# A change to a kernel

A Trainium2 kernel in Tile. Each change is traced through the code before it is run; then its result is given, and at the end why.

## The inputs

From the reference program:

~~~python
D_MODEL = 1024
BATCH = 1
SEQ = 512
DEPTH = 1
HEAD_DIM = 64
SB_HEADS = 8
SW_HEADS = 8
SW_KV_HEADS = 2
SW_GROUP = SW_HEADS // SW_KV_HEADS
WINDOW = 128
BLOCK = 128
D_FF = 4 * D_MODEL
PLE_DIM = 256
N_BUCKETS = 32
MAX_DISTANCE = 128
EPS = 1e-6
SB_W = SB_HEADS * HEAD_DIM
SW_QW = SW_HEADS * HEAD_DIM
SW_KVW = SW_KV_HEADS * HEAD_DIM
IN_COLS = 3 * SB_W + SW_QW + 2 * SW_KVW + 2 * D_MODEL
kernel_name = "stick_breaking_swa_sink_hybrid_block"
_first_inputs = setup_inputs
_narrow_inputs = setup_inputs
_drawn_inputs = setup_inputs
def setup_inputs(seed: int = 0) -> dict:
    key = jax.random.key(seed)
    ks = jax.random.split(key, 20)
    f32 = jnp.float32
    def nrm(k, shape, fan_in):
        return jax.random.normal(k, shape, f32) * (fan_in ** -0.5)
    return {
        "x": jax.random.normal(ks[0], (BATCH, SEQ, D_MODEL), f32),
        "p": jax.random.normal(ks[1], (DEPTH, BATCH, SEQ, PLE_DIM), f32),
        "w_in": nrm(ks[2], (DEPTH, D_MODEL, IN_COLS), D_MODEL),
        "w_up_a": nrm(ks[3], (DEPTH, SB_W, D_MODEL), SB_W),
        "w_up_b": nrm(ks[4], (DEPTH, SW_QW, D_MODEL), SW_QW),
        "w_o": nrm(ks[5], (DEPTH, D_MODEL, D_MODEL), D_MODEL),
        "w_ff1": nrm(ks[6], (DEPTH, D_MODEL, D_FF), D_MODEL),
        "w_ff2": nrm(ks[7], (DEPTH, D_FF, D_MODEL), D_FF),
        "w_pe": nrm(ks[8], (DEPTH, PLE_DIM, D_MODEL), PLE_DIM),
        "w_pg": nrm(ks[9], (DEPTH, D_MODEL, D_MODEL), D_MODEL),
        "g_mix": 1.0 + 0.01 * jax.random.normal(ks[10], (DEPTH, D_MODEL), f32),
        "g_mlp": 1.0 + 0.01 * jax.random.normal(ks[11], (DEPTH, D_MODEL), f32),
        "g_pe": 1.0 + 0.01 * jax.random.normal(ks[12], (DEPTH, D_MODEL), f32),
        "g_final": 1.0 + 0.01 * jax.random.normal(ks[13], (D_MODEL,), f32),
        "sinks": 0.5 * jax.random.normal(ks[14], (DEPTH, SW_HEADS), f32),
        "rel_bias": 0.5 * jax.random.normal(ks[15], (N_BUCKETS, SW_HEADS), f32),
    }
def setup_inputs(seed=0):
    import zlib
    import numpy as np
    out = dict(_first_inputs(seed))
    spreads = {}
    factors = {}
    for name, (base, spread) in spreads.items():
        noise = np.random.default_rng([zlib.crc32(name.encode()), seed]).standard_normal(out[name].shape)
        drawn = base * np.exp(spread * noise) if base else spread * noise
        out[name] = __import__('jax').numpy.asarray(drawn.astype(out[name].dtype))
    for name, factor in factors.items():
        out[name] = (out[name] * factor).astype(out[name].dtype)
    return out
def setup_inputs(seed=0):
    out = dict(_narrow_inputs(seed))
    wider = {'g_mix': 12.0, 'g_mlp': 7.61, 'g_pe': 12.0, 'g_final': 6.2, 'sinks': 12.0}
    for name, times in wider.items():
        mean = out[name].mean()
        out[name] = (mean + times * (out[name] - mean)).astype(out[name].dtype)
    return out
def setup_inputs(seed=0):
    import zlib
    import numpy as np
    out = dict(_drawn_inputs(seed))
    spreads = {}
    factors = {'g_pe': 3.916}
    for name, (base, spread) in spreads.items():
        noise = np.random.default_rng([zlib.crc32(name.encode()), seed]).standard_normal(out[name].shape)
        drawn = base * np.exp(spread * noise) if base else spread * noise
        out[name] = __import__('jax').numpy.asarray(drawn.astype(out[name].dtype))
    for name, factor in factors.items():
        out[name] = (out[name] * factor).astype(out[name].dtype)
    return out
~~~

## The kernel

This version passes the check below.

~~~python
import math
from contextlib import ExitStack
import numpy as np
import concourse.bass as bass
import concourse.tile as tile
from concourse import mybir
from concourse.masks import make_identity
from concourse._compat import with_exitstack
F32 = mybir.dt.float32
F32R = mybir.dt.float32r
I32 = mybir.dt.int32
AF = mybir.ActivationFunctionType
ALU = mybir.AluOpType
P = 128
S = 512
D = 1024
HD = 64
DFF = 4096
PLE = 256
NT = S // P
KD = D // P
U = 1024
EPS = 1e-6
NEG = -1.0e30
QS = HD ** -0.5
N_BUCKETS = 32
MAX_DISTANCE = 128
WARM = 12
FIRST = 3
FOUR = ("p", "p", "z", "z")
QA, KA, VA, QB, KB, VB, GA, GB = 0, 512, 1024, 1536, 2048, 2176, 2304, 3328
SB_OFF = {3: 0, 2: 512, 0: 896, 1: 1024}
SB_W = 1280
@with_exitstack
def trunk(ctx, tc, xT_in, pT_in, w_in, w_up_a, w_up_b, w_o, w_ff1, w_ff2, w_pe, w_pg, g_final, pack, scratch, out):
    nc = tc.nc
    cpool = ctx.enter_context(tc.tile_pool(name="cpool", bufs=1))
    wpool = ctx.enter_context(tc.tile_pool(name="wpool", bufs=1))
    spool = ctx.enter_context(tc.tile_pool(name="spool", bufs=1))
    bpool = ctx.enter_context(tc.tile_pool(name="bpool", bufs=2))
    apool = ctx.enter_context(tc.tile_pool(name="apool", bufs=4))
    tpool = ctx.enter_context(tc.tile_pool(name="tpool", bufs=4))
    pspool = ctx.enter_context(tc.tile_pool(name="pspool", bufs=1, space=bass.MemoryType.PSUM))
    slots = {"h": 16, "x": 8, "a": 8, "qk": 12, "w": 12, "t": 4}
    banks = {"p": 3, "z": 2, "at": 2, "o": 1}
    every = ["p", "p", "p", "z", "z", "at", "at", "o"]
    def f32(ap):
        return ap.bitcast(F32)
    def slot(name, tag, dt=F32):
        return spool.tile([P, S], dt, tag=tag, name=name, bufs=slots[tag])
    def pair(name, tag):
        return slot(name + "h", tag, F32R), slot(name + "l", tag, F32R)
    def big(name, i):
        return bpool.tile([P, 2048], F32R, tag=f"big{i}", name=name, bufs=2)
    def small(name, n):
        return tpool.tile([P, n], F32, tag=f"t{n}", name=name)
    def bank(name, tag="p"):
        return pspool.tile([P, S], F32, tag=tag, name=name, bufs=banks[tag])
    def split(hi, lo, src, g=None):
        if g is None:
            nc.scalar.copy(hi, src)
            nc.vector.tensor_tensor(lo, src, f32(hi), op=ALU.subtract)
        else:
            nc.scalar.activation(hi, src, AF.Copy, scale=g)
            nc.vector.scalar_tensor_tensor(lo, src, g, f32(hi), op0=ALU.mult, op1=ALU.subtract)
    count = [0]
    def unit(src, n, dest=None):
        count[0] += 1
        i = count[0]
        raw = wpool.tile([P, U], F32, tag="raw", name=f"wr{i}", bufs=4)
        nc.sync.dma_start(raw, src)
        hi, lo = dest or [wpool.tile([P, U], F32R, tag=f"w{e}", name=f"w{e}{i}", bufs=3) for e in ("hi", "lo")]
        split(hi, lo, raw)
        return [b.rearrange("p (k c) -> p k c", c=n) for b in (hi, lo)]
    def mm3(ps, ahi, alo, bhi, blo, start, stop):
        nc.tensor.matmul(ps, ahi, bhi, start=start, stop=False)
        nc.tensor.matmul(ps, ahi, blo, start=False, stop=False)
        nc.tensor.matmul(ps, alo, bhi, start=False, stop=stop)
    def columns(ps, w, acts, c=0, start=True, stop=True):
        whi, wlo = w
        n = len(acts)
        for k, (hi, lo) in enumerate(acts):
            mm3(ps, whi[:, k, c:c + P], wlo[:, k, c:c + P], hi, lo, start and k == 0, stop and k == n - 1)
    def rsqrt(name, v, n):
        y = small(name + "y", n)
        t = small(name + "t", n)
        w = small(name + "w", n)
        ts, tt = nc.vector.tensor_scalar, nc.vector.tensor_tensor
        def residue():
            if n == 1:
                nc.vector.scalar_tensor_tensor(w, y, v, y, op0=ALU.mult, op1=ALU.mult)
            else:
                tt(w, y, y, op=ALU.mult)
                tt(w, w, v, op=ALU.mult)
        ts(y.bitcast(I32), v.bitcast(I32), -0.5, 0x5F1FFFF9, op0=ALU.mult, op1=ALU.add)
        residue()
        ts(t, w, -0.703952253, 0.703952253 * 2.38924456, op0=ALU.mult, op1=ALU.add)
        tt(y, y, t, op=ALU.mult)
        residue()
        ts(t, w, 0.375, -1.25, op0=ALU.mult, op1=ALU.add)
        if n == 1:
            ts(t, t, w, 1.875, op0=ALU.mult, op1=ALU.add)
        else:
            tt(t, t, w, op=ALU.mult)
            ts(t, t, 1.875, None, op0=ALU.add)
        tt(y, y, t, op=ALU.mult)
        return y
    def rsqrt_mean(name, ss, n):
        v = small(name + "v", n)
        nc.vector.tensor_scalar(v, ss, 1.0 / D, EPS, op0=ALU.mult, op1=ALU.add)
        return rsqrt(name, v, n)
    ident = cpool.tile([P, P], F32, name="ident")
    ones = cpool.tile([P, P], F32, name="ones")
    nc.vector.memset(ones, 1.0)
    warm = small("warm", 1)
    nc.scalar.activation(warm, ones[:, 0:1], AF.Exp)
    wps = bank("warm", "o")
    for i in range(WARM):
        nc.tensor.matmul(wps[:, :P], ones, ones, start=True, stop=True)
    pk = cpool.tile([P, 168], F32, name="pk")
    nc.scalar.dma_start(pk, pack)
    sink = pk[:, 24:32]
    def gcol(i, k):
        return pk[:, 8 * i + k:8 * i + k + 1]
    make_identity(nc, ident)
    def row_bcast(name, r):
        d = slot(name + "d", "t")
        for t in range(NT):
            nc.vector.tensor_scalar(d[:, t * P:(t + 1) * P], ident, r[:, t:t + 1], None, op0=ALU.mult)
        ps = bank(name + "ps", "o")
        nc.tensor.matmul(ps, ones, d, start=True, stop=True)
        rb = cpool.tile([P, S], F32, tag="rb", name=name)
        nc.vector.tensor_copy(rb, ps)
        return rb
    def mean_rsqrt(name, accs):
        ps = bank(name + "ss", "o")
        for t in range(NT):
            for i, acc in enumerate(accs):
                nc.tensor.matmul(ps[:, 2 * t:2 * t + 1], acc[:, t * P:(t + 1) * P], ones[:, 0:1],
                                 start=(i == 0), stop=(i == len(accs) - 1))
        return rsqrt_mean(name, ps.rearrange("p (a b) -> p a b", b=2)[:, 0:4, 0], 4)
    xk = [slot(f"xk{k}", "x") for k in range(KD)]
    h1 = [pair(f"h1_{k}", "h") for k in range(KD)]
    with tc.manual_schedule(engines={mybir.EngineType.Activation, mybir.EngineType.DVE}):
        wk = unit(w_in[0], P)
        for k in range(KD):
            if k == FIRST:
                wv = unit(w_in[1], P)
            nc.sync.dma_start(xk[k], xT_in[k * P:(k + 1) * P, :])
            split(*h1[k], xk[k], gcol(0, k))
        wq0 = unit(w_in[2], P)
        sq = []
        for k in range(KD):
            sq.append(slot(f"s1sq{k}", "w"))
            nc.scalar.activation(sq[k], xk[k], AF.Square)
            if k % 4:
                e = nc.gpsimd if k < 4 else nc.vector
                e.tensor_tensor(sq[k // 4 * 4], sq[k // 4 * 4], sq[k], op=ALU.add)
        wq1 = unit(w_in[3], P)
        r1 = cpool.tile([P, 4], F32, name="r1")
        nc.vector.tensor_copy(r1, mean_rsqrt("r1", [sq[0], sq[4]]))
        rb = row_bcast("rb1", r1)
    kps = bank("kb")
    columns(kps, wk, h1)
    vps = bank("vb")
    columns(vps, wv, h1)
    qps = []
    for i in range(4):
        qps.append(bank(f"qb{i}", ("p", "z", "z", "at")[i]))
        columns(qps[i], (wq0, wq1)[i] if i < 2 else unit(w_in[2 + i], P), h1)
    bps = bank("bps", "o")
    nc.tensor.matmul(bps[:8, :P], pk[:N_BUCKETS, 160:168], pk[:N_BUCKETS, 32:160], start=True, stop=True)
    cvec = slot("cvec", "w")[:8]
    nc.gpsimd.memset(cvec, NEG)
    nc.vector.tensor_copy(cvec[:, P - 1:2 * P - 1], bps[:8, :P])
    nc.gpsimd.dma_start(scratch, cvec)
    hank = []
    for i in range(4):
        h = slot(f"hank{i}", "a").rearrange("p (a b) -> p a b", a=2)
        nc.gpsimd.dma_start(h, bass.AP(scratch.tensor, scratch.offset + 2 * i * S, [[1, P], [S, 2], [1, 256]]))
        hank.append(h)
    def scaled(t, ps, row):
        nc.vector.tensor_tensor(t, ps, row, op=ALU.mult)
        return t
    def q_stack(name, ps, tag):
        t = scaled(slot(name + "t", "t"), ps, rb)
        e = slot(name + "e", tag, F32R)
        o = slot(name + "o", tag, F32R)
        nc.scalar.mul(e[0:64], t[0:64], QS)
        nc.scalar.mul(o[64:128], t[64:128], QS)
        nc.vector.scalar_tensor_tensor(e[64:128], t[0:64], QS, f32(e[0:64]), op0=ALU.mult, op1=ALU.subtract)
        nc.vector.scalar_tensor_tensor(o[0:64], t[64:128], QS, f32(o[64:128]), op0=ALU.mult, op1=ALU.subtract)
        return e, o
    def k_dup(name, ps, tag):
        t = scaled(slot(name + "t", "t"), ps, rb)
        e = slot(name + "e", tag, F32R)
        o = slot(name + "o", tag, F32R)
        nc.scalar.copy(e[0:64], t[0:64])
        nc.scalar.copy(o[64:128], t[64:128])
        nc.scalar.copy(e[64:128], t[0:64])
        nc.scalar.copy(o[0:64], t[64:128])
        return t, e, o
    t, kbe, kbo = k_dup("kb", kps, "a")
    kle = slot("kble", "a", F32R)
    klo = slot("kblo", "a", F32R)
    for a, b in ((0, 64), (64, 128)):
        nc.vector.tensor_tensor(kle[a:b], t[0:64], f32(kbe[0:64]), op=ALU.subtract)
        nc.vector.tensor_tensor(klo[a:b], t[64:128], f32(kbo[64:128]), op=ALU.subtract)
    kb_hi, kb_lo = (kbe, kbo), (kle, klo)
    t = scaled(slot("vbt", "t"), vps, rb)
    ps = bank("vbT", "o")
    for i in range(NT):
        nc.tensor.transpose(ps[:, i * P:(i + 1) * P], t[:, i * P:(i + 1) * P], ident)
    ps = ps.rearrange("p (s c) -> p s c", s=NT)
    vb = cpool.tile([P, NT, 2, 2, HD], F32R, tag="vb", name="vb")
    for kv in range(2):
        src = ps[:, :, kv * HD:(kv + 1) * HD]
        split(vb[:, :, kv, kv, :], vb[:, :, kv, 1 - kv, :], src)
    qb = []
    for i in range(4):
        qb += q_stack(f"qb{i}", qps[i], "x")
    va2 = [big(f"va{i}", 0).rearrange("p (s a b c d) -> p s a b c d", s=2, a=4, b=2, c=2) for i in range(2)]
    va = [va2[t // 2][:, t % 2] for t in range(NT)]
    ob_hi = big("ob_hi", 1)
    ob_lo = big("ob_lo", 1)
    def sliding(n):
        nk = 256 if n else 128
        per = S // nk
        k0 = (n - 1) * P if n else 0
        m = small(f"m{n}", 8)
        acc = small(f"acc{n}", 8)
        e_of = {}
        for kv in range(2):
            s = apool.tile([P, SB_W], F32, tag="sb", name=f"s{n}_{kv}")
            for h0 in range(4 * kv, 4 * kv + 4, per):
                ps = bank(f"z{n}_{h0}", "z")
                for h in range(h0, h0 + per):
                    c = (h - h0) * nk
                    lhs = qb[h][:, n * P:(n + 1) * P]
                    nc.tensor.matmul(ps[:, c:c + nk], lhs, kb_hi[kv][:, k0:k0 + nk], start=True, stop=False)
                    nc.tensor.matmul(ps[:, c:c + nk], lhs, kb_lo[kv][:, k0:k0 + nk], start=False, stop=True)
                for h in range(h0, h0 + per):
                    c = (h - h0) * nk
                    e_of[h] = s[:, (h % 4) * nk:(h % 4 + 1) * nk]
                    nc.vector.tensor_tensor_reduce(
                        e_of[h], ps[:, c:c + nk], hank[h // 2][:, h % 2, nk - 1::-1], 1.0, sink[:, h:h + 1],
                        ALU.add, ALU.max, accum_out=m[:, h:h + 1])
        neg = small(f"neg{n}", 8)
        nc.vector.tensor_scalar(neg, m, -1.0, None, op0=ALU.mult)
        es = small(f"es{n}", 8)
        nc.vector.tensor_tensor(es, sink, neg, op=ALU.add)
        nc.scalar.activation(es, es, AF.Exp)
        for h in range(8):
            nc.scalar.activation(e_of[h], e_of[h], AF.Exp, bias=neg[:, h:h + 1], accum_out=acc[:, h:h + 1])
        nc.vector.tensor_tensor(acc, acc, es, op=ALU.add)
        rd = small(f"rd{n}", 8)
        nc.vector.reciprocal(rd, acc)
        for h in range(8):
            nc.scalar.mul(e_of[h], e_of[h], rd[:, h:h + 1])
        ob32 = slot(f"ob32_{n}", "w")
        for kv in range(2):
            po = bank(f"o{n}_{kv}", "o")
            nb = nk // P
            for b in range(nb):
                pt = bank(f"pt{n}_{kv}_{b}", "at")
                for g in range(4):
                    nc.tensor.transpose(pt[:, g * P:(g + 1) * P], e_of[kv * 4 + g][:, b * P:(b + 1) * P], ident)
                hi, lo = pair(f"pT{n}_{kv}_{b}", "w")
                split(hi, lo, pt)
                lhs = vb[:, n - nb + 1 + b, kv, :, :]
                nc.tensor.matmul(po, lhs, hi, start=(b == 0), stop=False)
                nc.tensor.matmul(po, lhs, lo, start=False, stop=(b == nb - 1))
            a, o = kv * HD, (1 - kv) * HD
            tmp = slot(f"otmp{n}_{kv}", "w")
            nc.scalar.copy(tmp[a:a + HD], po[o:o + HD])
            nc.vector.tensor_tensor(ob32[a:a + HD], po[a:a + HD], tmp[a:a + HD], op=ALU.add)
        v = ob32.rearrange("p (g t) -> p g t", g=4)
        dst = [b.rearrange("p (g t) -> p g t", g=4)[:, :, n * P:(n + 1) * P] for b in (ob_hi, ob_lo)]
        split(*dst, v)
    ob = [(ob_hi[:, g * S:(g + 1) * S], ob_lo[:, g * S:(g + 1) * S]) for g in range(4)]
    def values():
        for c in range(2):
            w = [unit(w_in[6 + 2 * c + i], 256) for i in range(2)]
            ps = [bank(f"va{c}{i}") for i in range(2)]
            for t in range(NT):
                cols = slice(t * P, (t + 1) * P)
                dst = ps[t // 2][:, t % 2 * 256:(t % 2 + 1) * 256]
                for k in range(KD):
                    whi, wlo = [b[:, k % 4, :] for b in w[k // 4]]
                    hi, lo = h1[k]
                    mm3(dst, hi[:, cols], lo[:, cols], whi, wlo, k == 0, k == KD - 1)
            for t in range(NT):
                src = ps[t // 2][:, t % 2 * 256:(t % 2 + 1) * 256].rearrange("p (a b d) -> p a b d", a=2, b=2)
                dst = va[t][:, 2 * c:2 * c + 2]
                for par in range(2):
                    split(dst[:, :, par, par, :], dst[:, :, par, 1 - par, :], src[:, :, par, :], r1[:, t:t + 1])
    qk = {}
    def project(pr):
        ps = bank(f"qa{pr}")
        columns(ps, unit(w_in[10 + 2 * pr], P), h1)
        q2 = q_stack(f"qa{pr}", ps, "qk")
        ps = bank(f"ka{pr}")
        columns(ps, unit(w_in[11 + 2 * pr], P), h1)
        t, *k2 = k_dup(f"ka{pr}", ps, "qk")
        kl = [slot(f"ka{pr}l{par}", "qk", F32R) for par in range(2)]
        for par in range(2):
            a = par * HD
            for b in (0, HD):
                nc.vector.tensor_tensor(kl[par][b:b + HD], t[a:a + HD], f32(k2[par][a:a + HD]), op=ALU.subtract)
        qk[pr] = (q2, k2, kl)
    oa = []
    def breaking(pr):
        q2, k2, kl = qk[pr]
        o32 = slot(f"oa32_{pr}", "w")
        for par in range(2):
            h = 2 * pr + par
            a, o = par * HD, (1 - par) * HD
            q, k, kb = q2[par], k2[par], kl[par]
            beta = apool.tile([P, SB_W], F32, tag="sb", name=f"beta{h}")
            keep = apool.tile([P, SB_W], F32, tag="sb", name=f"keep{h}")
            for tiles in ((3,), (2, 0), (1,)):
                ps = bank(f"sz{h}_{tiles[0]}", "z")
                c = 0
                for i in tiles:
                    w = P * (i + 1)
                    cols = slice(i * P, (i + 1) * P)
                    nc.tensor.matmul(ps[:, c:c + w], q[:, cols], k[:, :w], start=True, stop=False)
                    nc.tensor.matmul(ps[:, c:c + w], q[:, cols], kb[:, :w], start=False, stop=True)
                    c += w
                c0 = SB_OFF[tiles[0]]
                nc.scalar.activation(keep[:, c0:c0 + c], ps[:, :c], AF.Sigmoid, scale=-1.0)
                nc.scalar.activation(beta[:, c0:c0 + c], ps[:, :c], AF.Sigmoid)
            for tl, fill in ((keep, 1.0), (beta, 0.0)):
                three = bass.AP(tl.tensor, tl[:, 384:512].offset, [list(tl.ap[0]), [384, 3], [1, P]])
                nc.gpsimd.affine_select(out=three, in_=three, pattern=[[0, 3], [-1, P]], compare_op=ALU.is_gt,
                                        fill=fill, base=0, channel_multiplier=1)
                one = tl[:, 896:1024]
                nc.gpsimd.affine_select(out=one, in_=one, pattern=[[-1, P]], compare_op=ALU.is_gt,
                                        fill=fill, base=0, channel_multiplier=1)
            for i in range(NT):
                c0, w = SB_OFF[i], P * (i + 1)
                rev = keep[:, c0:c0 + w][:, ::-1]
                nc.vector.tensor_tensor_scan(rev, rev, rev, 1.0, op0=ALU.mult, op1=ALU.min)
            nc.vector.tensor_tensor(beta[:, :SB_W - 1], beta[:, :SB_W - 1], keep[:, 1:], op=ALU.mult)
            po = bank(f"so{h}", "o")
            at = {}
            for group in ((0,), (1, 3), (2,)):
                pt = bank(f"at{h}_{group[0]}", "at")
                hi, lo = pair(f"aT{h}_{group[0]}", "w")
                c = 0
                for j in group:
                    at[j] = (hi, lo, c)
                    for i in range(j, NT):
                        c0 = SB_OFF[i] + j * P
                        nc.tensor.transpose(pt[:, c:c + P], beta[:, c0:c0 + P], ident)
                        c += P
                split(hi[:, :c], lo[:, :c], pt[:, :c])
            for j in range(NT):
                hi, lo, c = at[j]
                w = S - j * P
                lhs = va[j][:, pr, par, :, :]
                nc.tensor.matmul(po[:, j * P:], lhs, hi[:, c:c + w], start=(j == 0), stop=False)
                nc.tensor.matmul(po[:, j * P:], lhs, lo[:, c:c + w], start=False, stop=(j == NT - 1))
            tmp = slot(f"satmp{h}", "w")
            nc.scalar.copy(tmp[a:a + HD], po[o:o + HD])
            nc.vector.tensor_tensor(o32[a:a + HD], po[a:a + HD], tmp[a:a + HD], op=ALU.add)
        o2 = pair(f"oa{pr}", "a")
        split(*o2, o32)
        oa.append(o2)
    gate = {}
    def gates(name, i):
        for m in (2 * i, 2 * i + 1):
            ps = bank(f"{name}g{m}")
            columns(ps, unit(w_in[(18 if name == "a" else 26) + m], P), h1)
            g = scaled(slot(f"{name}t{m}", "x" if name == "b" else "t"), ps, rb)
            nc.scalar.activation(g, g, AF.Sigmoid)
            gate[name, m] = g
    def outputs(name, i):
        w = unit((w_up_a if name == "a" else w_up_b)[i], 256)
        for j in range(2):
            m = 2 * i + j
            g = gate[name, m]
            ps = bank(f"{name}y{m}")
            columns(ps, w, oa if name == "a" else ob, j * P)
            nc.vector.tensor_tensor(g, g, ps, op=ALU.mult)
    sliding(0)
    sliding(1)
    sliding(2)
    values()
    project(0)
    sliding(3)
    breaking(0)
    for pr in range(1, 4):
        project(pr)
        breaking(pr)
    for i in range(4):
        gates("b", i)
    for i in range(4):
        outputs("b", i)
    merged = []
    mg = []
    for i in range(4):
        if i % 2 == 0:
            mg.append([big(f"mg{i}{e}", i // 2) for e in range(2)])
        if i == 0:
            gates("a", 0)
            gates("a", 1)
        elif i > 1:
            gates("a", i)
        outputs("a", i)
        for j in range(2):
            m = 2 * i + j
            g = gate["a", m]
            nc.vector.tensor_tensor(g, g, gate["b", m], op=ALU.add)
            merged.append([b[:, (m % 4) * S:(m % 4 + 1) * S] for b in mg[-1]])
            split(*merged[m], g)
    pT = []
    for k in range(2):
        t = slot(f"pt{k}", "t")
        nc.sync.dma_start(t, pT_in[k * P:(k + 1) * P, :])
        pT.append(pair(f"pT{k}", "w"))
        split(*pT[k], t)
    pe = [[slot(f"pe{t}{j}", "a") for j in range(2)] for t in range(NT)]
    def embed(j):
        whi, wlo = unit(w_pe[j], S)
        ps = [bank(f"pe{j}_{t}", FOUR[t]) for t in range(NT)]
        for k in range(2):
            for t in range(NT):
                cols = slice(t * P, (t + 1) * P)
                mm3(ps[t], pT[k][0][:, cols], pT[k][1][:, cols], whi[:, k, :], wlo[:, k, :], k == 0, k == 1)
        for t in range(NT):
            nc.scalar.copy(pe[t][j], ps[t])
    xT = [slot(f"x1_{m}", "x") for m in range(KD)]
    h2 = []
    sq = []
    for m in range(KD):
        if m in (2, 4):
            embed(m // 2 - 1)
        nc.sync.dma_start(xT[m], xT_in[m * P:(m + 1) * P, :])
        ps = bank(f"wo{m}")
        columns(ps, unit(w_o[m], P), merged)
        nc.vector.tensor_tensor(xT[m], xT[m], ps, op=ALU.add)
        h2.append(pair(f"h2_{m}", "h"))
        split(*h2[m], xT[m], gcol(1, m))
        sq.append(slot(f"s2sq{m}", "w"))
        nc.scalar.activation(sq[m], xT[m], AF.Square)
        if m:
            nc.gpsimd.tensor_tensor(sq[0], sq[0], sq[m], op=ALU.add)
    rb2 = row_bcast("rb2", mean_rsqrt("r2", [sq[0]]))
    for f in range(2):
        u = []
        ub = [big(f"ub{f}_{i}", i // 2) for i in range(4)]
        for m in range(16):
            ps = bank(f"f{f}_{m}", every[m % 8])
            columns(ps, unit(w_ff1[16 * f + m], P), h2)
            t = scaled(slot(f"ft{f}_{m}", "t"), ps, rb2)
            nc.vector.scalar_tensor_tensor(t, t, 0.0, t, op0=ALU.max, op1=ALU.mult)
            if m < 8:
                u.append(pair(f"u{f}_{m}", "qk" if m < 6 else "w"))
            else:
                i = m - 8
                u.append([ub[2 * (i // 4) + e][:, (i % 4) * S:(i % 4 + 1) * S] for e in range(2)])
            split(*u[-1], t)
        for m in range(KD):
            ps = bank(f"y{f}_{m}", every[m % 8])
            for kk in range(2):
                columns(ps, unit(w_ff2[(f * KD + m) * 2 + kk], P), u[8 * kk:8 * kk + 8], 0, kk == 0, kk == 1)
            nc.vector.tensor_tensor(xT[m], xT[m], ps, op=ALU.add)
    h3 = []
    for m in range(KD):
        h3.append(pair(f"h3_{m}", "h"))
        split(*h3[m], xT[m], gcol(2, m))
    gf = cpool.tile([P, D], F32, tag="vb", name="gf")
    nc.sync.dma_start(gf, bass.AP(g_final.tensor, g_final.offset, [[0, P], [1, D]]))
    x2 = [apool.tile([P, D], F32, tag="sb", name=f"x2_{t}") for t in range(NT)]
    ss = small("ss3", 4)
    for j in range(2):
        for t in range(NT):
            ps = bank(f"x2p{t}{j}", "at")
            for k in range(4):
                nc.tensor.transpose(ps[:, k * P:(k + 1) * P], xT[4 * j + k][:, t * P:(t + 1) * P], ident)
            nc.vector.tensor_copy(x2[t][:, j * S:(j + 1) * S], ps)
    for t in range(NT):
        junk = bpool.tile([P, D], F32, tag="big0", name=f"junc{t}")
        nc.scalar.activation(junk, x2[t], AF.Square, accum_out=ss[:, t:t + 1])
    r3 = rsqrt_mean("r3", ss, 4)
    sums = [small(f"ssd{t}", 3) for t in range(NT)]
    def injected(t, ps, c0, n, part):
        cols = slice(c0, c0 + n)
        g = slot(f"pgs{t}_{part}", "t")[:, :n]
        nc.scalar.activation(g, ps, AF.Sigmoid, scale=r3[:, t:t + 1])
        nc.vector.tensor_tensor(g, g, pe[t][c0 // S][:, c0 % S:c0 % S + n], op=ALU.mult)
        dst = x2[t][:, cols]
        nc.vector.tensor_tensor(dst, dst, g, op=ALU.add)
        if t < NT - 1:
            nc.scalar.activation(g, dst, AF.Square, accum_out=sums[t][:, part:part + 1])
        else:
            nc.vector.tensor_tensor_reduce(g, dst, dst, 1.0 / D, sums[t][:, part - 1:part] if part else EPS,
                                           ALU.mult, ALU.add, accum_out=sums[t][:, part:part + 1])
        nc.gpsimd.tensor_tensor(dst, dst, gf[:, cols], op=ALU.mult)
    ps = [bank(f"pg0_{t}", FOUR[t]) for t in range(NT)]
    for c in range(4):
        whi, wlo = unit(w_pg[c], S)
        for k in range(2):
            hi, lo = h3[2 * c + k]
            for t in range(NT):
                cols = slice(t * P, (t + 1) * P)
                mm3(ps[t], hi[:, cols], lo[:, cols], whi[:, k], wlo[:, k], c == 0 and k == 0, c == 3 and k == 1)
    for t in range(NT):
        injected(t, ps[t], 0, S, 0)
    wl = [big(f"wpg{i}", i // 2) for i in range(4)]
    wlast = [unit(w_pg[4 + c], S, [wl[2 * (c // 2) + e][:, c % 2 * U:(c % 2 + 1) * U] for e in range(2)]) for c in range(4)]
    for t in range(NT):
        n = 2 if t == NT - 1 else 1
        w = S // n
        for i in range(n):
            ps = bank(f"pg1_{t}{i}", ("p", "z", "p", "at", "z")[t + i])
            for k in range(KD):
                hi, lo = h3[k]
                whi, wlo = [b[:, k % 2, i * w:(i + 1) * w] for b in wlast[k // 2]]
                mm3(ps[:, :w], hi[:, t * P:(t + 1) * P], lo[:, t * P:(t + 1) * P], whi, wlo, k == 0, k == KD - 1)
            injected(t, ps[:, :w], S + i * w, w, 1 + i)
        if n == 1:
            v = small(f"v4_{t}", 1)
            nc.vector.tensor_scalar(v, sums[t][:, 0:1], 1.0 / D, EPS, op0=ALU.mult, op1=ALU.add)
            nc.vector.tensor_scalar(v, sums[t][:, 1:2], 1.0 / D, v, op0=ALU.mult, op1=ALU.add)
        else:
            v = sums[t][:, 2:3]
        r4 = rsqrt(f"r4_{t}", v, 1)
        for j, e in enumerate((nc.sync, nc.scalar)):
            dst = x2[t][:, j * S:(j + 1) * S]
            if j == 0:
                nc.vector.tensor_scalar(dst, dst, r4[:, 0:1], None, op0=ALU.mult)
            else:
                nc.scalar.mul(dst, dst, r4[:, 0:1])
            e.dma_start(out[t * P:(t + 1) * P, j * S:(j + 1) * S], dst)
def _bucket_onehot():
    d = np.arange(P)
    exact = N_BUCKETS // 2
    df = np.maximum(d, 1).astype(np.float32)
    large = exact + (
        np.log(df / np.float32(exact)) / np.float32(math.log(MAX_DISTANCE / exact)) * np.float32(N_BUCKETS - exact)
    ).astype(np.int32)
    bucket = np.where(d < exact, d, np.minimum(large, N_BUCKETS - 1))
    hot = np.zeros((N_BUCKETS, P), np.float32)
    hot[bucket, d] = 1.0
    return hot
def _units(w, col0, ncols, k0=0, nk=None):
    nk = nk or w.shape[0] // P - k0
    a = w[k0 * P:(k0 + nk) * P, col0:col0 + ncols]
    return a.reshape(nk, P, ncols).transpose(1, 0, 2).reshape(P, nk * ncols)
def _layout(x, p, w_in, w_up_a, w_up_b, w_o, w_ff1, w_ff2, w_pe, w_pg, g_mix, g_mlp, g_pe, g_final, sinks, rel_bias):
    pack = np.zeros((P, 168), np.float32)
    for i, g in enumerate((g_mix, g_mlp, g_pe)):
        pack[:, 8 * i:8 * i + 8] = g.reshape(KD, P).T
    pack[:, 24:32] = sinks.reshape(1, 8)
    pack[:N_BUCKETS, 32:160] = _bucket_onehot()
    pack[:N_BUCKETS, 160:168] = rel_bias
    w_in, w_up_a, w_up_b, w_o, w_ff1, w_ff2, w_pe, w_pg = [
        w.reshape(w.shape[-2:]) for w in (w_in, w_up_a, w_up_b, w_o, w_ff1, w_ff2, w_pe, w_pg)]
    ins = [(KB, P), (VB, P)] + [(QB + P * i, P) for i in range(4)]
    win = [_units(w_in, c, n) for c, n in ins]
    win += [_units(w_in, VA + 256 * c, 256, 4 * i, 4) for c in range(2) for i in range(2)]
    win += [_units(w_in, c + P * i, P) for i in range(4) for c in (QA, KA)]
    win += [_units(w_in, c + P * i, P) for c in (GA, GB) for i in range(KD)]
    heads = w_up_b.reshape(2, 4, HD, D).transpose(1, 0, 2, 3).reshape(4 * P, D)
    return {
        "xT": x.reshape(S, D).T,
        "pT": p.reshape(S, PLE).T,
        "w_in": np.stack(win),
        "w_up_a": np.stack([_units(w_up_a, 256 * i, 256) for i in range(4)]),
        "w_up_b": np.stack([_units(heads, 256 * i, 256) for i in range(4)]),
        "w_o": np.stack([_units(w_o, P * m, P) for m in range(KD)]),
        "w_ff1": np.stack([_units(w_ff1, P * m, P) for m in range(DFF // P)]),
        "w_ff2": np.stack([_units(w_ff2, P * m, P, 16 * f + 8 * k, 8) for f in range(2) for m in range(KD) for k in range(2)]),
        "w_pe": np.stack([_units(w_pe, S * j, S) for j in range(2)]),
        "w_pg": np.stack([_units(w_pg, S * j, S, 2 * c, 2) for j in range(2) for c in range(4)]),
        "g_final": g_final.reshape(D),
        "pack": pack,
    }
def kernel(**inputs):
    import concourse.bacc as _bacc
    import concourse.tile as _tile
    from concourse.bass_utils import run_bass_kernel_spmd as _run
    nc = _bacc.Bacc("TRN2", target_bir_lowering=False, num_devices=1, dynamic_dma_scratch_size=2048)
    arrays, args = {}, []
    for name, a in _layout(**{k: np.asarray(v) for k, v in inputs.items()}).items():
        arrays[f"in_{name}"] = np.ascontiguousarray(a)
        args.append(nc.dram_tensor(f"in_{name}", a.shape, F32, kind="ExternalInput").ap())
    args.append(nc.dram_tensor("bias_line", (8, S), F32, kind="Internal").ap())
    args.append(nc.dram_tensor("out", (S, D), F32, kind="ExternalOutput").ap())
    with _tile.TileContext(nc, schedule_with_timeline_sim=True) as tc:
        trunk(tc, *args)
    r = _run(nc, [arrays], core_ids=[0])
    return np.asarray(r.results[0]["out"]).reshape(1, S, D)
~~~

## The check

Each version is built for the chip and then run in the instruction-level simulator with its race detector on. The run must end, and the outputs must be finite and agree with the reference within bounds. A version can fail by a data race, a semaphore race, a deadlock, NaN or inf, wrong values, a read of memory that it has not written, or a refusal by the build. The simulator fills memory that was never written with NaN and refuses most reads of bytes that still belong to an earlier tile. Tile gives a tile its slot at its first write; tiles of one tag take their slots in the order in which the code first writes them, while other ready work may be reordered; a deadlock over slots is found when the kernel is built.

## Change 1, to the kernel above

~~~diff
--- before.py
+++ after.py
@@ -32,14 +32,16 @@
 SB_OFF = {3: 0, 2: 512, 0: 896, 1: 1024}
 SB_W = 1280
 @with_exitstack
-def trunk(ctx, tc, xT_in, pT_in, w_in, w_up_a, w_up_b, w_o, w_ff1, w_ff2, w_pe, w_pg, g_final, pack, scratch, out):
+def trunk(ctx, tc, xT_in, x_in, pT_in, w_in, w_up_a, w_up_b, w_o, w_ff1, w_ff2, w_pe, w_pg, g_final, pack, scratch, out):
     nc = tc.nc
     cpool = ctx.enter_context(tc.tile_pool(name="cpool", bufs=1))
     wpool = ctx.enter_context(tc.tile_pool(name="wpool", bufs=1))
-    spool = ctx.enter_context(tc.tile_pool(name="spool", bufs=1))
+    hpool = ctx.enter_context(tc.tile_pool(name="hpool", bufs=1))
     bpool = ctx.enter_context(tc.tile_pool(name="bpool", bufs=2))
-    apool = ctx.enter_context(tc.tile_pool(name="apool", bufs=4))
     tpool = ctx.enter_context(tc.tile_pool(name="tpool", bufs=4))
+    mixing = ExitStack()
+    spool = mixing.enter_context(tc.tile_pool(name="spool", bufs=1))
+    apool = mixing.enter_context(tc.tile_pool(name="apool", bufs=4))
     pspool = ctx.enter_context(tc.tile_pool(name="pspool", bufs=1, space=bass.MemoryType.PSUM))
     slots = {"h": 16, "x": 8, "a": 8, "qk": 12, "w": 12, "t": 4}
     banks = {"p": 3, "z": 2, "at": 2, "o": 1}
@@ -47,11 +49,11 @@
     def f32(ap):
         return ap.bitcast(F32)
     def slot(name, tag, dt=F32):
-        return spool.tile([P, S], dt, tag=tag, name=name, bufs=slots[tag])
+        return (hpool if tag in "hx" else spool).tile([P, S], dt, tag=tag, name=name, bufs=slots[tag])
     def pair(name, tag):
         return slot(name + "h", tag, F32R), slot(name + "l", tag, F32R)
-    def big(name, i):
-        return bpool.tile([P, 2048], F32R, tag=f"big{i}", name=name, bufs=2)
+    def big(name, i, dt=F32R):
+        return bpool.tile([P, 2048], dt, tag=f"big{i}", name=name, bufs=2)
     def small(name, n):
         return tpool.tile([P, n], F32, tag=f"t{n}", name=name)
     def bank(name, tag="p"):
@@ -72,10 +74,10 @@
         hi, lo = dest or [wpool.tile([P, U], F32R, tag=f"w{e}", name=f"w{e}{i}", bufs=3) for e in ("hi", "lo")]
         split(hi, lo, raw)
         return [b.rearrange("p (k c) -> p k c", c=n) for b in (hi, lo)]
-    def mm3(ps, ahi, alo, bhi, blo, start, stop):
-        nc.tensor.matmul(ps, ahi, bhi, start=start, stop=False)
-        nc.tensor.matmul(ps, ahi, blo, start=False, stop=False)
-        nc.tensor.matmul(ps, alo, bhi, start=False, stop=stop)
+    def mm3(ps, ahi, alo, bhi, blo, start, stop, more=False):
+        nc.tensor.matmul(ps, ahi, bhi, start=start, stop=False, skip_group_check=more)
+        nc.tensor.matmul(ps, ahi, blo, start=False, stop=False, skip_group_check=more)
+        nc.tensor.matmul(ps, alo, bhi, start=False, stop=stop, skip_group_check=more)
     def columns(ps, w, acts, c=0, start=True, stop=True):
         whi, wlo = w
         n = len(acts)
@@ -129,7 +131,7 @@
             nc.vector.tensor_scalar(d[:, t * P:(t + 1) * P], ident, r[:, t:t + 1], None, op0=ALU.mult)
         ps = bank(name + "ps", "o")
         nc.tensor.matmul(ps, ones, d, start=True, stop=True)
-        rb = cpool.tile([P, S], F32, tag="rb", name=name)
+        rb = spool.tile([P, S], F32, tag="rb", name=name)
         nc.vector.tensor_copy(rb, ps)
         return rb
     def mean_rsqrt(name, accs):
@@ -414,98 +416,174 @@
             nc.vector.tensor_tensor(g, g, gate["b", m], op=ALU.add)
             merged.append([b[:, (m % 4) * S:(m % 4 + 1) * S] for b in mg[-1]])
             split(*merged[m], g)
-    pT = []
+    mixing.close()
+    fpool = ctx.enter_context(tc.tile_pool(name="fpool", bufs=1))
+    def plain(name):
+        return fpool.tile([P, U], F32, tag="raw", name=name, bufs=10)
+    def factor(name):
+        return [fpool.tile([P, U], F32R, tag=f"m{e}", name=f"m{e}{name}", bufs=3) for e in ("hi", "lo")]
+    def half(name, tag, n):
+        return fpool.tile([P, S], F32, tag=tag, name=name, bufs=n)
+    x2 = [[slot(f"x2_{t}{j}", "x") for j in range(2)] for t in range(NT)]
+    ss = [small(f"ss2_{j}", 4) for j in range(2)]
+    for j in range(2):
+        for t in range(NT):
+            nc.sync.dma_start(x2[t][j], x_in[t * P:(t + 1) * P, j * S:(j + 1) * S])
+        ps = [bank(f"wo{j}_{t}", (FOUR, ("at", "at", "o", "p"))[j][t]) for t in range(NT)]
+        for c in range(4):
+            whi, wlo = unit(w_o[4 * j + c], S)
+            for k in range(2):
+                hi, lo = merged[2 * c + k]
+                for t in range(NT):
+                    cols = slice(t * P, (t + 1) * P)
+                    mm3(ps[t], hi[:, cols], lo[:, cols], whi[:, k], wlo[:, k], c == 0 and k == 0, c == 3 and k == 1)
+        for t in range(NT):
+            nc.vector.tensor_tensor(x2[t][j], x2[t][j], ps[t], op=ALU.add)
+            junk = half(f"junk{j}{t}", "e", 3)
+            nc.scalar.activation(junk, x2[t][j], AF.Square, accum_out=ss[j][:, t:t + 1])
+    nc.vector.tensor_tensor(ss[0], ss[0], ss[1], op=ALU.add)
+    r2 = rsqrt_mean("r2", ss[0], 4)
+    xn = [plain(f"xn{t}") for t in range(NT)]
+    for t in range(NT):
+        nc.scalar.mul(xn[t][:, :S], x2[t][0], r2[:, t:t + 1])
+        nc.vector.tensor_scalar(xn[t][:, S:], x2[t][1], r2[:, t:t + 1], None, op0=ALU.mult)
+    pT = plain("pT").rearrange("p (k c) -> p k c", k=2)
     for k in range(2):
-        t = slot(f"pt{k}", "t")
-        nc.sync.dma_start(t, pT_in[k * P:(k + 1) * P, :])
-        pT.append(pair(f"pT{k}", "w"))
-        split(*pT[k], t)
-    pe = [[slot(f"pe{t}{j}", "a") for j in range(2)] for t in range(NT)]
-    def embed(j):
+        nc.sync.dma_start(pT[:, k], pT_in[k * P:(k + 1) * P, :])
+    phl = [b.rearrange("p (k c) -> p k c", k=2) for b in factor("pT")]
+    split(*phl, pT)
+    pe = [[half(f"pe{t}{j}", "pe", 8) for j in range(2)] for t in range(NT)]
+    for j in range(2):
         whi, wlo = unit(w_pe[j], S)
         ps = [bank(f"pe{j}_{t}", FOUR[t]) for t in range(NT)]
         for k in range(2):
             for t in range(NT):
                 cols = slice(t * P, (t + 1) * P)
-                mm3(ps[t], pT[k][0][:, cols], pT[k][1][:, cols], whi[:, k, :], wlo[:, k, :], k == 0, k == 1)
+                mm3(ps[t], phl[0][:, k, cols], phl[1][:, k, cols], whi[:, k, :], wlo[:, k, :], k == 0, k == 1)
         for t in range(NT):
             nc.scalar.copy(pe[t][j], ps[t])
-    xT = [slot(f"x1_{m}", "x") for m in range(KD)]
-    h2 = []
-    sq = []
-    for m in range(KD):
-        if m in (2, 4):
-            embed(m // 2 - 1)
-        nc.sync.dma_start(xT[m], xT_in[m * P:(m + 1) * P, :])
-        ps = bank(f"wo{m}")
-        columns(ps, unit(w_o[m], P), merged)
-        nc.vector.tensor_tensor(xT[m], xT[m], ps, op=ALU.add)
-        h2.append(pair(f"h2_{m}", "h"))
-        split(*h2[m], xT[m], gcol(1, m))
-        sq.append(slot(f"s2sq{m}", "w"))
-        nc.scalar.activation(sq[m], xT[m], AF.Square)
-        if m:
-            nc.gpsimd.tensor_tensor(sq[0], sq[0], sq[m], op=ALU.add)
-    rb2 = row_bcast("rb2", mean_rsqrt("r2", [sq[0]]))
-    for f in range(2):
-        u = []
-        ub = [big(f"ub{f}_{i}", i // 2) for i in range(4)]
-        for m in range(16):
-            ps = bank(f"f{f}_{m}", every[m % 8])
-            columns(ps, unit(w_ff1[16 * f + m], P), h2)
-            t = scaled(slot(f"ft{f}_{m}", "t"), ps, rb2)
-            nc.vector.scalar_tensor_tensor(t, t, 0.0, t, op0=ALU.max, op1=ALU.mult)
-            if m < 8:
-                u.append(pair(f"u{f}_{m}", "qk" if m < 6 else "w"))
+    h2 = [pair(f"h2_{k}", "h") for k in range(KD)]
+    for k in range(KD):
+        ps = bank(f"h2p{k}", every[k])
+        for t in range(NT):
+            nc.tensor.transpose(ps[:, t * P:(t + 1) * P], xn[t][:, k * P:(k + 1) * P], ident)
+        split(*h2[k], ps, gcol(1, k))
+    both = [half(f"both{t}", "e", 3) for t in range(2)]
+    tt = nc.vector.tensor_tensor
+    def products(q, ua, ub):
+        a11, a21 = [ua[:, :, i * 256:(i + 1) * 256] for i in range(2)]
+        a12, a22 = [ub[:, :, i * 256:(i + 1) * 256] for i in range(2)]
+        b11, b12, b21, b22, t3 = [[None] * 2 for _ in range(5)]
+        def load(name, c, kh, jh):
+            b = plain(f"{name}_{q}{c}")
+            nc.sync.dma_start(b, w_ff2[((q * 2 + kh) * 2 + jh) * 2 + c])
+            return b
+        for c in range(2):
+            b11[c], b12[c], b22[c] = load("b11", c, 0, 0), load("b12", c, 0, 1), load("b22", c, 1, 1)
+            t3[c] = plain(f"t3_{q}{c}")
+            tt(t3[c], b22[c], b12[c], op=ALU.subtract)
+            tt(b12[c], b12[c], b11[c], op=ALU.subtract)
+        t1, t2 = b12, b11
+        def area(name, tags):
+            return [bank(f"{name}{q}_{i}", tags[i]) for i in range(2)]
+        def product(name, a, b, ps, start, stop):
+            m = [x.rearrange("p (k c) -> p k c", k=4) for x in factor(f"{name}{q}")]
+            split(*m, a)
+            for c in range(2):
+                count[0] += 1
+                w = [wpool.tile([P, U], F32R, tag=f"w{e}", name=f"w{e}{count[0]}", bufs=3) for e in ("hi", "lo")]
+                split(*w, b[c])
+                whi, wlo = [x.rearrange("p (k c) -> p k c", k=2) for x in w]
+                for k in range(2):
+                    for i in range(2):
+                        cols = slice(i * P, (i + 1) * P)
+                        mm3(ps[i], m[0][:, 2 * c + k, cols], m[1][:, 2 * c + k, cols], whi[:, k], wlo[:, k],
+                            start and c == 0 and k == 0, stop and c == 1 and k == 1, not start)
+        def onto(ps, i, j):
+            for t in range(2):
+                tt(x2[2 * i + t][j], x2[2 * i + t][j], ps[t], op=ALU.add)
+        def mix(name, x, y, op):
+            s = fpool.tile([P, U], F32, tag="s", name=f"{name}_{q}", bufs=2).rearrange("p (k c) -> p k c", k=4)
+            tt(s, x, y, op=op)
+            return s
+        pa, pc, pb = area("pa", ("z", "z")), area("pc", ("at", "at")), area("pb", ("o", "p"))
+        product("p1", a11, b11, pa, True, True)
+        for c in range(2):
+            tt(t2[c], t3[c], b11[c], op=ALU.add)
+            b21[c] = load("b21", c, 1, 0)
+        s1 = mix("s1", a21, a22, ALU.add)
+        s2 = mix("s2", s1, a11, ALU.subtract)
+        product("p6", s2, t2, pc, True, True)
+        for t in range(2):
+            if q == 0:
+                nc.scalar.copy(both[t], pa[t])
             else:
-                i = m - 8
-                u.append([ub[2 * (i // 4) + e][:, (i % 4) * S:(i % 4 + 1) * S] for e in range(2)])
-            split(*u[-1], t)
-        for m in range(KD):
-            ps = bank(f"y{f}_{m}", every[m % 8])
-            for kk in range(2):
-                columns(ps, unit(w_ff2[(f * KD + m) * 2 + kk], P), u[8 * kk:8 * kk + 8], 0, kk == 0, kk == 1)
-            nc.vector.tensor_tensor(xT[m], xT[m], ps, op=ALU.add)
-    h3 = []
-    for m in range(KD):
-        h3.append(pair(f"h3_{m}", "h"))
-        split(*h3[m], xT[m], gcol(2, m))
+                tt(both[t], both[t], pa[t], op=ALU.add)
+        product("p2", a12, b21, pa, False, True)
+        onto(pc, 1, 0)
+        product("p5", s1, t1, pc, False, True)
+        onto(pa, 0, 0)
+        product("p7", mix("s3", a11, a21, ALU.subtract), t3, pb, True, True)
+        onto(pc, 1, 1)
+        t4 = b21
+        for c in range(2):
+            tt(t4[c], b21[c], t2[c], op=ALU.subtract)
+        tt(s2, a12, s2, op=ALU.subtract)
+        product("p3", s2, b22, pc, False, True)
+        onto(pb, 1, 1)
+        if q == 3:
+            for i, j in ((0, 1), (1, 0), (1, 1)):
+                onto(both, i, j)
+        product("p4", a22, t4, pb, False, True)
+        onto(pc, 0, 1)
+        onto(pb, 1, 0)
+    for q in range(4):
+        uu = [big(f"u{q}{i}", i, F32).rearrange("p (k c) -> p k c", k=4) for i in range(2)]
+        for m in range(8):
+            ps = bank(f"f{q}_{m}")
+            columns(ps, unit(w_ff1[8 * q + m], P), h2)
+            u = uu[m // 4][:, m % 4]
+            nc.scalar.activation(u, ps, AF.Relu)
+            tt(u, u, ps, op=ALU.mult)
+        products(q, *uu)
     gf = cpool.tile([P, D], F32, tag="vb", name="gf")
     nc.sync.dma_start(gf, bass.AP(g_final.tensor, g_final.offset, [[0, P], [1, D]]))
-    x2 = [apool.tile([P, D], F32, tag="sb", name=f"x2_{t}") for t in range(NT)]
-    ss = small("ss3", 4)
-    for j in range(2):
-        for t in range(NT):
-            ps = bank(f"x2p{t}{j}", "at")
-            for k in range(4):
-                nc.tensor.transpose(ps[:, k * P:(k + 1) * P], xT[4 * j + k][:, t * P:(t + 1) * P], ident)
-            nc.vector.tensor_copy(x2[t][:, j * S:(j + 1) * S], ps)
-    for t in range(NT):
-        junk = bpool.tile([P, D], F32, tag="big0", name=f"junc{t}")
-        nc.scalar.activation(junk, x2[t], AF.Square, accum_out=ss[:, t:t + 1])
-    r3 = rsqrt_mean("r3", ss, 4)
+    h3 = [pair(f"h3_{k}", "h") for k in range(KD)]
+    turn = (4, 5, 6, 7, 0, 1, 2, 3)
+    for n, k in enumerate(turn):
+        ps = bank(f"h3p{k}", every[n])
+        for t in range(NT):
+            nc.tensor.transpose(ps[:, t * P:(t + 1) * P], x2[t][k // 4][:, k % 4 * P:(k % 4 + 1) * P], ident)
+        split(*h3[k], ps, gcol(2, k))
+    ss = [small(f"ss3_{j}", 4) for j in range(2)]
+    for j in (1, 0):
+        for t in range(NT):
+            junk = half(f"junc{j}{t}", "e", 3)
+            nc.scalar.activation(junk, x2[t][j], AF.Square, accum_out=ss[j][:, t:t + 1])
+    nc.vector.tensor_tensor(ss[0], ss[0], ss[1], op=ALU.add)
+    r3 = rsqrt_mean("r3", ss[0], 4)
     sums = [small(f"ssd{t}", 3) for t in range(NT)]
     def injected(t, ps, c0, n, part):
-        cols = slice(c0, c0 + n)
-        g = slot(f"pgs{t}_{part}", "t")[:, :n]
+        j, c = divmod(c0, S)
+        g = half(f"pgs{t}_{part}", "e", 3)[:, :n]
         nc.scalar.activation(g, ps, AF.Sigmoid, scale=r3[:, t:t + 1])
-        nc.vector.tensor_tensor(g, g, pe[t][c0 // S][:, c0 % S:c0 % S + n], op=ALU.mult)
-        dst = x2[t][:, cols]
+        nc.vector.tensor_tensor(g, g, pe[t][j][:, c:c + n], op=ALU.mult)
+        dst = x2[t][j][:, c:c + n]
         nc.vector.tensor_tensor(dst, dst, g, op=ALU.add)
         if t < NT - 1:
             nc.scalar.activation(g, dst, AF.Square, accum_out=sums[t][:, part:part + 1])
         else:
             nc.vector.tensor_tensor_reduce(g, dst, dst, 1.0 / D, sums[t][:, part - 1:part] if part else EPS,
                                            ALU.mult, ALU.add, accum_out=sums[t][:, part:part + 1])
-        nc.gpsimd.tensor_tensor(dst, dst, gf[:, cols], op=ALU.mult)
+        nc.gpsimd.tensor_tensor(dst, dst, gf[:, c0:c0 + n], op=ALU.mult)
     ps = [bank(f"pg0_{t}", FOUR[t]) for t in range(NT)]
-    for c in range(4):
+    for n, c in enumerate((2, 3, 0, 1)):
         whi, wlo = unit(w_pg[c], S)
         for k in range(2):
             hi, lo = h3[2 * c + k]
             for t in range(NT):
                 cols = slice(t * P, (t + 1) * P)
-                mm3(ps[t], hi[:, cols], lo[:, cols], whi[:, k], wlo[:, k], c == 0 and k == 0, c == 3 and k == 1)
+                mm3(ps[t], hi[:, cols], lo[:, cols], whi[:, k], wlo[:, k], n == 0 and k == 0, n == 3 and k == 1)
     for t in range(NT):
         injected(t, ps[t], 0, S, 0)
     wl = [big(f"wpg{i}", i // 2) for i in range(4)]
@@ -528,7 +606,7 @@
             v = sums[t][:, 2:3]
         r4 = rsqrt(f"r4_{t}", v, 1)
         for j, e in enumerate((nc.sync, nc.scalar)):
-            dst = x2[t][:, j * S:(j + 1) * S]
+            dst = x2[t][j]
             if j == 0:
                 nc.vector.tensor_scalar(dst, dst, r4[:, 0:1], None, op0=ALU.mult)
             else:
@@ -566,13 +644,15 @@
     heads = w_up_b.reshape(2, 4, HD, D).transpose(1, 0, 2, 3).reshape(4 * P, D)
     return {
         "xT": x.reshape(S, D).T,
+        "x": x.reshape(S, D),
         "pT": p.reshape(S, PLE).T,
         "w_in": np.stack(win),
         "w_up_a": np.stack([_units(w_up_a, 256 * i, 256) for i in range(4)]),
         "w_up_b": np.stack([_units(heads, 256 * i, 256) for i in range(4)]),
-        "w_o": np.stack([_units(w_o, P * m, P) for m in range(KD)]),
+        "w_o": np.stack([_units(w_o, S * j, S, 2 * c, 2) for j in range(2) for c in range(4)]),
         "w_ff1": np.stack([_units(w_ff1, P * m, P) for m in range(DFF // P)]),
-        "w_ff2": np.stack([_units(w_ff2, P * m, P, 16 * f + 8 * k, 8) for f in range(2) for m in range(KD) for k in range(2)]),
+        "w_ff2": np.stack([_units(w_ff2, S * j, S, 8 * q + 4 * k + 2 * c, 2)
+                           for q in range(4) for k in range(2) for j in range(2) for c in range(2)]),
         "w_pe": np.stack([_units(w_pe, S * j, S) for j in range(2)]),
         "w_pg": np.stack([_units(w_pg, S * j, S, 2 * c, 2) for j in range(2) for c in range(4)]),
         "g_final": g_final.reshape(D),
~~~

### Trace

1. The hunks in order.
- `trunk` gains `x_in`; `_layout` adds `"x"` in second place.
- Pools: `hpool` is new; `spool` and `apool` move under `mixing`, opened after `tpool`.
- `slot` sends tags h and x to `hpool`; `big` takes a dtype.
- `mm3` gains `more`, passed as `skip_group_check`.
- `rb` moves from `cpool` to `spool`.
- The tail: `mixing.close()`, then `fpool` (raw 10, mhi/mlo 3, e 3, pe 8, s 2); token-major `x2`; a seven-product form of `w_ff2` on banks z, at, o, p; `h2` and `h3` by PE transpose.
- `injected` and the store index `x2[t][j]`; the `w_pg` order becomes (2,3,0,1).
- `w_o` and `w_ff2` are laid out as [P, 2×512] units.

2. Arguments. The dict order xT, x, pT matches `xT_in, x_in, pT_in`. `tag in "hx"` is true for "h" and "x" and false for a, qk, w, t.

3. Pool release. Is any `spool` or `apool` tile read after `mixing.close()`? `merged` lives in `bpool`. `row_bcast`, `mean_rsqrt` and `rb` are not used again, and later `slot` calls use only x and h. `spool` and `apool` are the last SBUF pools opened before the close; `pspool` is PSUM.

4. SBUF, KiB per partition. `fpool`: raw 40, mhi+mlo 24, e 6, pe 16, s 8, total 94. Released: (8+12+12+4)×2 + 2 = 74, plus `apool` 4×5 = 20, also 94. The attention phase holds the same tags as before, with `rb` only moved. The peak does not grow once the released range is reused.

5. w_o. Unit `4*j+c` is columns j×512, k tiles 2c and 2c+1, paired with `merged[2*c+k]`. The output is [tokens, 512]. At j=0 the banks are p,p,z,z; at j=1 they are at,at,o,p, the third p slot. Tag x has 8 slots: `x2[0][0]` waits for a `gate["b"]` tile, whose last read is in the merge loop, independent of `x2`. `ss[j][:, t]` is written for t=0..3 before the sum. Tag t4 has 4 slots: ss0, ss1, v, y; `t` needs one more. `ss[1]` is dead after the add, `ss[0]` after v, and `w` takes the second.

6. `h2`. `xn` is x2·r2 per token, then transposed, and `split(..., gcol(1, k))` scales by feature on the partition. The reciprocal RMS is now applied before the matmul, which is the same product. `u = Relu(ps)` then `tt(u, u, ps)` gives relu(z)·z = relu², with one PSUM input.

7. Algebra. `uu[0]` holds k tiles 0–3 of the quarter, `uu[1]` 4–7; the halves are tokens 0–255 and 256–511. Index `((q*2+kh)*2+jh)*2+c` matches the layout order q,k,j,c, with first tile 8q+4kh+2c. T3=B22−B12 is formed before `b12` becomes T1=B12−B11. T2=T3+B11, S1=A21+A22, S2=S1−A11, S3=A11−A21, S4=A12−S2. The targets are C11=P1+P2, C12=P1+P6+P5+P3, C22=P1+P6+P7+P5, C21=P1+P6+P7−A22(T2−B21).
- (0,0) gets pa = P1+P2.
- (1,0) gets P6, then pb = P7+A22(B21−T2), and P1 from `both`.
- (1,1) gets P6+P5, P7 and `both`.
- (0,1) gets P6+P5+P3 and `both`.
All four match. `both` sums P1 over q=0..3 and is applied at q=3, after its last add.

8. In-place order. `tt(t2[c], t3[c], b11[c])` overwrites `b11` after p1's split read it. `t4` overwrites `b21` after p2, and `s2` is rewritten after p6's split. Each is a write after a read on one tile, which Tile orders.

9. Reopened groups. p2 runs on `pa` with start False after a stop and a read. The Trainium skill, PSUM — Partial Sum Buffer, states that the last flag has no effect on the bits, that a matmul without the first flag adds where the bit is set, and that a synchronised read in mid-group is allowed. Each `ps[i]` is its own bank, written over all 128×512 by a start=True matmul, and no other start lands there while the tile lives. The `skip_group_check` keyword is not defined in the printed lines.

10. PSUM slots. Per q: pa holds z,z; pc at,at; pb o and one p. The `f` banks use p. At q=1, `f1_0` finds two p slots free even while `pb[1]` of q=0 lives. At q=1..3, `pa` waits for `onto(pa, 0, 0)` of the previous q, which depends on nothing later. No cycle forms.

11. Tag raw in `fpool`, 10 slots. xn0–3 and pT take 5 and die with `h2` and `phl`. Per q: b11, b12, b22, t3 twice make 8, and `b21` twice makes 10. All ten are live at p2, which fills the tag exactly. At q=0 `b21[1]` is the 15th tile and needs the xn and pT tiles gone; they depend only on earlier work. At q=1 the first load waits for a q=0 tile. `b12` frees at p5, `t3` at p7, `b22` at p3, `b11` and `b21` by p4, and none needs a q=1 tile. q=3 is the same.

12. Tags s, m, w. s has 2 slots: s1, s2, then s3 needs s1 dead. Its last reader is p5's split, before p7, while s2 lives to p3. The mhi/mlo tiles die with each product. Does a prefetching `unit(w_ff1...)` of q+1 starve whi? Tiles of one tag are first written in code order, which puts those writes after p4's.

13. Tag e, 3 slots. The eight `junk` tiles rotate and die. `both[0..1]` are first written at q=0 and die at q=3. The `junc` tiles come later in code and read the final `x2`. The `g` tiles follow.

14. `bpool`. `u{q}0` uses big0 and `u{q}1` big1, 2 slots each, waiting for `mg` tiles that w_o frees. At q=2 `u20` waits for `u00`, last read by `mix("s3")`. `wl` takes both slots of each tag after q=3's last reads.

15. Operands. F32R tiles (`m`, `w`, `phl`, `h2`, `h3`) are written only by `split`; the plain F32 tiles feed `split` and transposes with F32 `ident`. `split(*m, a)` has matching [P,4,256] views. No GpSimd instruction takes PSUM. Tag raw exists in two pools, each with its own slots.

16. `h3` and the end. `x2[t][k//4][:, k%4*P...]` is feature tile k. The first issued `w_pg` unit, c=2, has n==0 and carries start. `injected` part 0 gives (0,0), the j=1 calls give (1,0) or (1,256). `pe[t][j]` is written for both j. The transposes and squares read `x2` before `injected` overwrites it.

17. Precision. The sums add fp32 rounding on slightly larger terms, and every factor keeps its hi/lo split, so the error stays near fp32 level.

18. Weighing. No fault follows from the printed lines. The riskiest access is the accumulation onto `pa`, `pc` and `pb` after stop, closed by the earlier `start=True` over the whole bank. The exact-fit tags raw and s close in code order. The remaining risks are the equal 94 KiB reuse and the pool closing while `pspool` stays open. The forecast is a pass.

Verdict before the run: it passes the check (chance of passing: 77 in 100).

### Result

The version passed the check.

## Why change 1 passed

A near version deadlocked:

~~~text
DeadlockException: Deadlock detected!
Tile wr79_4094 (needed by I-4095, InstDMACopy from kernel.py::73) is waiting for a slot of tag 'raw' of pool 'wpool' (bufs=4); all of that tag's slots are held by wr75_3962, wr76_3995, wr77_4028, wr78_4061.
Tile s3_0_3761 (needed by I-3762, InstTensorTensor from kernel.py::507) is waiting for a slot of tag 's' of pool 'fpool' (bufs=2); all of that tag's slots are held by s1_0_3719, s2_0_3721.
Tile whi68_3821 (needed by I-3823, InstTensorCopy from kernel.py::63) is waiting for a slot of tag 'whi' of pool 'wpool' (bufs=3); all of that tag's slots are held by whi65_3767, whi66_3783, whi67_3805.
[cut]
~~~

From that version to this one (the hunks that bear on the fault; 8 others are left out):

~~~diff
--- before.py
+++ after.py
@@ -520,15 +520,16 @@
             else:
                 tt(both[t], both[t], pa[t], op=ALU.add)
-        product("p7", mix("s3", a11, a21, ALU.subtract), t3, pb, True, True)
+        product("p2", a12, b21, pa, False, True)
         onto(pc, 1, 0)
         product("p5", s1, t1, pc, False, True)
-        onto(pb, 1, 1)
-        product("p2", a12, b21, pa, False, True)
+        onto(pa, 0, 0)
+        product("p7", mix("s3", a11, a21, ALU.subtract), t3, pb, True, True)
         onto(pc, 1, 1)
         t4 = b21
         for c in range(2):
             tt(t4[c], b21[c], t2[c], op=ALU.subtract)
-        product("p3", mix("s4", a12, s2, ALU.subtract), b22, pc, False, True)
-        onto(pa, 0, 0)
+        tt(s2, a12, s2, op=ALU.subtract)
+        product("p3", s2, b22, pc, False, True)
+        onto(pb, 1, 1)
         if q == 3:
             for i, j in ((0, 1), (1, 0), (1, 1)):
~~~

The tightest place is tag `s` of `fpool`, `bufs=2`, which serves the mixed left factors of each quarter. The rule comes from the check and the message: a tile gets its slot at its first write, and a tag's tiles are first written in code order. The third `s` tile therefore needs one of the first two released by work that does not depend on it.

The message shows `s3_0_3761` waiting on slots held by `s1_0_3719` and `s2_0_3721`. In the near version `s1` is read by p5, which stood after `product("p7", mix("s3", ...))`. `s2` was held until `mix("s4", a12, s2, ALU.subtract)`, which needs an `s` slot itself and must follow `s3`, so that slot could not come free first. The message is cut, so the link that holds p5 behind p7 is not named; it is likely the code order of the `factor` tiles and the `whi` tiles. The waits on `whi68_3821` and `wr79_4094` likely follow from this stall.

Here `product("p5", s1, t1, pc, False, True)` comes before `mix("s3", ...)`, so p5's split frees `s1`'s slot. `tt(s2, a12, s2, op=ALU.subtract)` forms S4 in place, so no quarter has a fourth `s` tile. Either edit alone: not run.

The trace in hindsight. Step 12 decided it: `s3` needs `s1` dead, and p5's split precedes p7. Step 11's counts (ten per quarter, 15th tile) hold.

Step 5 has `t` and `w` in the wrong order ("`t` needs one more", "`w` takes the second"): `residue()` writes `w` before `t`, so, counted from `ss[0]`, `w` is the fifth tile and `t` the sixth; which freed slot each takes is not shown. The conclusion stands.

Step 9 left the unprinted `skip_group_check` open; step 4 assumed the released 94 KiB is reused. The result settles both, and the pool close with `pspool` open, for the build and simulator. For the chip, the reopened groups rest on the Trainium skill, PSUM — Partial Sum Buffer, not on this run.

To carry over. When a change passes more tiles through a tag than it has `bufs`, take each tile that must wait for a slot and check that some holder's last access does not depend on it, whether by data, by the code order in which a tag's tiles take their slots, by a wait for a slot of another tag, or by an order fixed on an engine as in `manual_schedule`.
